# A change to a kernel

A Trainium2 kernel in Tile for eight cores. Each change is traced through the code before it is run; then its result is given, and at the end why.

## The inputs

From the reference program:

~~~python
D_MODEL = 2048
BATCH = 1
SEQ = 512
DEPTH = 1
GRID_W = 64
HEAD_DIM = 128
N_Q_HEADS = 8
N_KV_HEADS = 2
Q_PER_KV = N_Q_HEADS // N_KV_HEADS
ATTN_W = N_Q_HEADS * HEAD_DIM
KV_W = N_KV_HEADS * HEAD_DIM
ROPE_THETA = 10000.0
Q_BLOCK = 128
HYENA_W = D_MODEL - ATTN_W
HYENA_GROUPS = 8
HYENA_ORDER = 2
SHORT_TAPS = 3
FILTER_EMB = 33
FILTER_HIDDEN = 64
DECAY_TARGET = 1e-2
FAST_DECAY_PCT = 0.3
SLOW_DECAY_PCT = 1.5
IN_W = (HYENA_ORDER + 1) * HYENA_W + ATTN_W + 2 * KV_W + 2 * D_MODEL
D_FF = -(-8 * D_MODEL // (3 * 256)) * 256
EPS = 1e-6
kernel_name = "hybrid_hyena_gqa_gated_encoder"
_drawn_inputs = setup_float32
def setup_float32(seed: int = 0) -> dict:
    key = jax.random.key(0)
    ks = jax.random.split(key, 32)
    f32 = jnp.float32
    def dense(k, shape, fan_in):
        return jax.random.normal(k, (DEPTH,) + shape, f32) * (fan_in ** -0.5)
    def gain(k, n):
        return 1.0 + 0.05 * jax.random.normal(k, (DEPTH, n), f32)
    def small(k, shape):
        return 0.01 * jax.random.normal(k, (DEPTH,) + shape, f32)
    return {
        "x": jax.random.normal(ks[0], (BATCH, SEQ, D_MODEL), f32),
        "mix_norm_g": gain(ks[1], D_MODEL),
        "w_in": dense(ks[2], (D_MODEL, IN_W), D_MODEL),
        "b_gate": small(ks[3], (2 * D_MODEL,)),
        "hy_conv_w": dense(ks[4], (SHORT_TAPS, (HYENA_ORDER + 1) * HYENA_W), SHORT_TAPS),
        "hy_conv_b": small(ks[5], ((HYENA_ORDER + 1) * HYENA_W,)),
        "flt_w1": dense(ks[6], (FILTER_EMB, FILTER_HIDDEN), FILTER_EMB),
        "flt_b1": small(ks[7], (FILTER_HIDDEN,)),
        "flt_w2": dense(ks[8], (FILTER_HIDDEN, FILTER_HIDDEN), FILTER_HIDDEN),
        "flt_b2": small(ks[9], (FILTER_HIDDEN,)),
        "flt_w3": dense(ks[10], (FILTER_HIDDEN, FILTER_HIDDEN), FILTER_HIDDEN),
        "flt_b3": small(ks[11], (FILTER_HIDDEN,)),
        "flt_w4": dense(ks[12], (FILTER_HIDDEN, 2 * HYENA_W), FILTER_HIDDEN),
        "flt_freq": gain(ks[13], FILTER_HIDDEN),
        "hy_bias": jax.random.normal(ks[14], (DEPTH, HYENA_W), f32),
        "q_norm_g": gain(ks[15], HEAD_DIM),
        "k_norm_g": gain(ks[16], HEAD_DIM),
        "w_br_hyena": dense(ks[17], (HYENA_W, D_MODEL), HYENA_W),
        "w_br_attn": dense(ks[18], (ATTN_W, D_MODEL), ATTN_W),
        "w_out": dense(ks[19], (D_MODEL, D_MODEL), D_MODEL),
        "ffn_norm_g": gain(ks[20], D_MODEL),
        "w_ffn_gate": dense(ks[21], (D_MODEL, D_FF), D_MODEL),
        "w_ffn_up": dense(ks[22], (D_MODEL, D_FF), D_MODEL),
        "w_ffn_down": dense(ks[23], (D_FF, D_MODEL), D_FF),
    }
def setup_float32(seed=0):
    import zlib
    import numpy as np
    out = dict(_drawn_inputs(seed))
    spreads = {}
    factors = {'b_gate': 22.102,
     'hy_conv_b': 6.436,
     'flt_b1': 8.0,
     'flt_b2': 8.0,
     'flt_b3': 8.0,
     'flt_freq': 8.0,
     'q_norm_g': 8.0,
     'k_norm_g': 8.0}
    for name, (base, spread) in spreads.items():
        noise = np.random.default_rng([zlib.crc32(name.encode()), seed]).standard_normal(out[name].shape)
        drawn = base * np.exp(spread * noise) if base else spread * noise
        out[name] = __import__('jax').numpy.asarray(drawn.astype(out[name].dtype))
    for name, factor in factors.items():
        out[name] = (out[name] * factor).astype(out[name].dtype)
    return out
def setup_inputs():
    return {k: jnp.asarray(v).astype(jnp.bfloat16) for k, v in setup_float32(0).items()}
~~~

## The kernel

This version passes the check below.

~~~python
import contextlib
import math
import numpy as np
import ml_dtypes
import concourse.bass as bass
from concourse import mybir
BF = mybir.dt.bfloat16
FH = mybir.dt.float16
F32 = mybir.dt.float32
ACT = mybir.ActivationFunctionType
OP = mybir.AluOpType
AX = mybir.AxisListType
ALL8 = ("core_a", "core_b", "hbm")
EPS = 1e-6
def input_shard_spec():
    return {
        "x": (None, ALL8, None),
        "w_br_hyena": (None, None, ALL8),
        "w_br_attn": (None, None, ALL8),
        "w_out": (None, None, ALL8),
        "w_ffn_gate": (None, None, ALL8),
        "w_ffn_up": (None, None, ALL8),
        "w_ffn_down": (None, None, ALL8),
        "ffn_norm_g": (None, ALL8),
        "hy_bias": (None, ALL8),
    }
def _tables():
    n = 512
    f = np.arange(n) + 0.5
    t = np.arange(n)
    fl = f[:256]
    perm = np.concatenate([np.arange(0, n, 2), np.arange(1, n, 2)])
    w4 = 2 * np.pi * np.outer(perm + 0.5, fl) / 1024.0
    wk = 2 * np.pi * np.outer(perm, fl) / 1024.0
    def mat(a):
        q = a.shape[0] // 128
        return a.reshape(q, 128, -1).transpose(1, 0, 2).reshape(128, -1)
    dft = np.stack(
        [mat(np.cos(w4)), mat(np.sin(w4)), mat(np.cos(w4.T)), mat(np.sin(w4.T)), mat(np.cos(wk)), mat(np.sin(wk))], axis=1
    )
    dft = np.ascontiguousarray(dft).astype(ml_dtypes.bfloat16)
    pos = np.arange(n, dtype=np.float64)
    tt = pos / (n - 1)
    fb = np.linspace(1e-4, 15, 16)
    ang = (2.0 * math.pi * pos / n)[:, None] * fb[None, :]
    z = np.concatenate([tt[:, None], np.cos(ang), -np.sin(ang)], axis=-1)
    zT = np.ascontiguousarray(z.T).astype(np.float32)
    maxd = math.log(1e-2) / 0.3
    mind = math.log(1e-2) / 1.5
    deltas = np.abs(np.linspace(mind, maxd, 1024))
    dec = np.exp(-tt[:, None] * deltas[None, :])
    decb = dec.copy()
    decb[0] = 0.0
    d2 = np.stack([dec, decb], axis=1)
    d2 = d2[perm].reshape(4, 128, 2, 8, 128).transpose(3, 1, 0, 2, 4)
    d2 = np.ascontiguousarray(d2).astype(ml_dtypes.bfloat16)
    inv = 10000.0 ** (-np.arange(0, 64, 2) / 64.0)
    row = np.repeat(np.arange(8), 64)
    col = np.tile(np.arange(64), 8)
    ar = row[:, None] * inv[None]
    ac = col[:, None] * inv[None]
    C = np.concatenate([np.cos(ar), np.cos(ar), np.cos(ac), np.cos(ac)], -1)
    S = np.concatenate([-np.sin(ar), np.sin(ar), -np.sin(ac), np.sin(ac)], -1)
    rope = np.stack([C.reshape(4, 128, 128).transpose(1, 0, 2), S.reshape(4, 128, 128).transpose(1, 0, 2)], axis=1)
    tab = np.concatenate([np.eye(128), rope.reshape(128, -1)], axis=1)
    tab = np.ascontiguousarray(tab).astype(np.float16)
    return dft, zT, d2, tab
def kernel(tc, ins, outs):
    nc = tc.nc
    V, S, G, T = nc.vector, nc.scalar, nc.gpsimd, nc.tensor
    out = outs[0]
    pid = nc.partition_id()
    dft_np, zT_np, dec_np, tab_np = _tables()
    dft_d = nc.inline_tensor(dft_np, name="dft_tab")
    zT_d = nc.inline_tensor(zT_np, name="z_tab")
    dec_d = nc.inline_tensor(dec_np, name="dec_tab")
    tab_d = nc.inline_tensor(tab_np, name="half_tab")
    x = ins["x"][0]
    w_in = ins["w_in"][0]
    GR = [list(range(8))]
    es = contextlib.ExitStack()
    with es:
        P = es.enter_context(tc.sbuf_pool(name="persist", bufs=1))
        psM = es.enter_context(tc.psum_pool(name="psM", bufs=4))
        psA = es.enter_context(tc.psum_pool(name="psA", bufs=4))
        xgE = [P.tile([128, 8, 2, 256], BF, name=f"xgE{h}") for h in range(2)]
        ssE = [P.tile([128, 8, 2], F32, name=f"ssE{h}") for h in range(2)]
        tab = P.tile([128, 1152], FH, name="tab")
        idh = tab[:, 0:128]
        rope = tab[:, 128:1152].rearrange("p (m t d) -> p m t d", m=2, t=4)
        idf = P.tile([128, 128], F32, name="idf")
        idb = P.tile([128, 128], BF, name="idb")
        ones_b = P.tile([128, 1], BF, name="ones_b")
        ones_w = P.tile([128, 128], BF, name="ones_w")
        xoT = P.tile([128, 8, 2, 64], BF, name="xoT")
        colf = P.tile([128, 19], F32, name="colf")
        bg = P.tile([128, 4], F32, name="bg")
        cw = colf[:, 0:9].rearrange("p (j g) -> p g j", j=3)
        cb = colf[:, 9:12]
        hb = colf[:, 16:17]
        gf = colf[:, 17:19]
        cc = es.enter_context(contextlib.ExitStack())
        A = cc.enter_context(tc.sbuf_pool(name="phase1", bufs=1))
        hT = A.tile([128, 4, 8, 64, 4], FH, name="hT")
        stE = A.tile([128, 8, 1], F32, name="stE")
        wkv = A.tile([128, 16, 64], BF, name="wkv")
        sA = A.tile([128, 16, 256], BF, name="sA")
        sB = A.tile([128, 16, 256], BF, name="sB")
        wq = sB[:, :, 128:256]
        wh = [sB[:, :, 0:128], sA[:, :, 128:256], sA[:, :, 0:128]]
        wg = [A.tile([128, 16, 256], BF, name=f"wg{g}") for g in range(2)]
        dft = A.tile([128, 4, 1024], BF, name="dft")
        kvr = A.tile([128, 4, 64], FH, name="kvr")
        wbh = A.tile([128, 8, 256], BF, name="wbh")
        wba = A.tile([128, 8, 256], BF, name="wba")
        wo = A.tile([128, 16, 256], BF, name="wo")
        yhE = A.tile([128, 8, 512], BF, name="yhE")
        yaE = A.tile([128, 8, 512], BF, name="yaE")
        mE = [A.tile([128, 8, 2, 256], BF, name=f"mE{h}") for h in range(2)]
        thg = A.tile([128, 4, 512], BF, name="thg")
        yh = A.tile([128, 512], BF, name="yh")
        ya = A.tile([128, 512], BF, name="ya")
        qs = A.tile([128, 4, 128], FH, name="qs")
        qsq = A.tile([128, 4], F32, name="qsq")
        mo = [A.tile([128, 2, 256], BF, name=f"mo{h}") for h in range(2)]
        kvE = A.tile([128, 8, 4, 64], FH, name="kvE")
        h3E = A.tile([64, 8, 64], BF, name="h3E")
        colx = contextlib.ExitStack()
        col = colx.enter_context(
            tc.collective(
                replica_groups=GR,
                shared_outs=[xoT[:], hT[:], stE[:], h3E[:], kvE[:], yhE[:], yaE[:], mE[0][:], mE[1][:], xgE[0][:], xgE[1][:], ssE[0][:], ssE[1][:]],
                sems=20,
            )
        )
        def gather(c, dst, src, sem, pat="R p f -> S p R f", wait=True, kw="repeat"):
            inc = c.remote_dma_broadcast_einops(dst, src, remote_sem=sem, **{kw: pat})
            if wait:
                c.wait_inc(sem, inc, acquire=[dst])
            return inc
        Wp = tc.sbuf_pool(name="work", bufs=1, reuse_waits="tile")
        W = Wp.__enter__()
        xw = W.tile([128, 1024], BF, name="f0")
        sqj = A.tile([128, 1024], BF, name="Rb")
        hw = W.tile([128, 4, 64, 4], FH, name="f2")
        hx = W.tile([128, 8, 2, 64], BF, name="pr")
        def hk(i):
            return i // 4, i % 4, (i % 2) * 8 + (i // 4) * 2 + (i % 4) // 2
        def hmm(out_, w, i):
            a, kk, k = hk(i)
            T.matmul(out_, w[:, k], hT[:, a].rearrange("p r t k -> p k (r t)")[:, kk], start=i == 0, stop=i == 15)
        def hst(out_, w, i, tt):
            a, kk, k = hk(i)
            T.matmul(out_, hT[:, a].rearrange("p r t k -> p k (r t)")[:, kk, tt * 128 : tt * 128 + 128], w[:, k], start=i == 0 and tt == 0, stop=i == 15 and tt == 3)
        def wcols(lo, n):
            return w_in[:, bass.ds(lo, n)].rearrange("(k p) c -> p k c", p=128)
        ET = mybir.EngineType
        es.enter_context(
            tc.manual_schedule(engines={ET.SP, ET.Pool, ET.Activation, ET.DVE, ET.PE})
        )
        pw = P.tile([128, 4], F32, name="pw")
        gx = A.tile([16, 128], BF, name="gx")
        zT = A.tile([33, 64], F32, name="zT")
        w1b = A.tile([33, 64], BF, name="w1b")
        w23b = A.tile([64, 2, 64], BF, name="w23b")
        w4b = A.tile([64, 2, 128], BF, name="w4b")
        fv = A.tile([64, 4], BF, name="fv")
        gqk = A.tile([128, 2, 128], BF, name="gqk")
        gsw = A.tile([128, 2, 128], BF, name="gsw")
        rt = A.tile([128, 2, 2, 4, 128], FH, name="rt")
        rows = A.tile([19, 128], BF, name="rows")
        dec = A.tile([128, 4, 2, 128], BF, name="dec")
        flight = []
        def sp(dst, src, window=3):
            if len(flight) >= window:
                nc.sync.keepalive_nop([nc.sync.lower_ap(flight[-window])])
            nc.sync.dma_start(dst, src)
            flight.append(dst)
        def halves(dst, src, n, window=3):
            sp(dst[:, 0 : n // 2], src[:, 0 : n // 2], window)
            sp(dst[:, n // 2 : n], src[:, n // 2 : n], window)
        G.memset(idb[:], 0.0)
        G.affine_select(
            out=idb[:], in_=idb[:], compare_op=OP.not_equal, fill=1.0, base=0, pattern=[[-1, 128]], channel_multiplier=1
        )
        G.memset(pw[:], -0.5)
        S.dma_start(gx[:], ins["mix_norm_g"][0].rearrange("(k p) -> k p", p=128))
        nc.sync.dma_start(xw[:], x.rearrange("t (h f) -> (t h) f", h=2))
        sp(wq, wcols(3072 + pid * 128, 128))
        G.memset(ones_b[:], 1.0)
        G.memset(ones_w[:], 1.0)
        gxf = A.tile([128, 16], F32, name="gxf")
        w1 = A.tile([33, 64], F32, name="w1")
        w23 = A.tile([64, 2, 64], F32, name="w23")
        fvf = A.tile([64, 4], F32, name="fvf")
        fsc = A.tile([64, 1], F32, name="fsc")
        st = A.tile([128, 1], F32, name="st")
        r1 = A.tile([128, 4], F32, name="r1")
        jq = A.tile([128, 128], BF, name="jq")
        Rb = A.tile([128, 512], F32, name="Rb")
        MAG = 12582912.0
        mlp_h = [zT]
        def mlp(l):
            pf = psA.tile([64, 64], F32, name="pf", tag="aux")
            T.matmul(pf[:], w1[:] if l == 0 else w23[:, l - 1], mlp_h[0][:], start=True, stop=True)
            v = A.tile([64, 64], F32, name="fvt")
            n = A.tile([64, 64], F32, name="fnt")
            V.tensor_scalar(v[:], pf[:], fvf[:, l : l + 1], fsc[:], OP.add, OP.mult)
            V.tensor_scalar(n[:], v[:], MAG, -MAG, OP.add, OP.add)
            V.tensor_tensor(v[:], v[:], n[:], OP.subtract)
            h = A.tile([64, 64], BF if l == 2 else F32, name=f"fh{l}")
            S.activation(h[:], v[:], ACT.Sin, scale=6.283185)
            mlp_h[0] = h
        wz = A.tile([128, 512], BF, name="yh")
        V.memset(wz[:], 0.0)
        def warm(n):
            pz_ = psA.tile([128, 512], F32, name="pwarm", tag="aux")
            for _ in range(n):
                T.matmul(pz_[:], wz[:, 0:128], wz[:], start=True, stop=True)
        warm(4)
        S.activation(st[0:1], pw[0:1, 0:1], ACT.Square)
        S.activation(sqj[:], xw[:], ACT.Square, accum_out=st[:])
        V.tensor_copy(idf[:], idb[:])
        i2 = A.tile([128, 64], F32, name="i2")
        V.tensor_tensor(i2[:], idf[:, 0:128:2], idf[:, 1:128:2], OP.add)
        pgx = psA.tile([128, 16], BF, name="pgx", tag="aux")
        pts = []
        for a in range(2):
            pt = psA.tile([128, 4, 128], BF, name="pt", tag="aux")
            for q in range(4):
                T.transpose(pt[:, q], xw[:, (a * 4 + q) * 128 : (a * 4 + q + 1) * 128], idb[:])
            pts.append(pt)
            if a == 0:
                T.transpose(pgx[:], gx[:], idb[0:16, 0:16])
        V.tensor_copy(gxf[:], pgx[:])
        for a in range(2):
            gv = gxf[:].rearrange("p (h j) -> p j h", h=2)[:, 4 * a : 4 * a + 4]
            for b in range(2):
                V.tensor_tensor(
                    hw[:, 2 * a + b].rearrange("p t (j h) -> p j h t", h=2),
                    pts[a][:, 2 * b : 2 * b + 2].rearrange("p j (t h) -> p j h t", h=2),
                    gv[:, 2 * b : 2 * b + 2].unsqueeze(3).to_broadcast([128, 2, 2, 64]),
                    OP.mult,
                )
        for a in range(2):
            for h in range(2):
                S.copy(
                    hx[:, h * 4 + 2 * a : h * 4 + 2 * a + 2].rearrange("p s c t -> p (s c) t"),
                    pts[a][:].rearrange("p j (t h) -> p j h t", h=2)[:, :, h],
                )
        def gather_x(a):
            gather(col, hT[:, a], hw[:, a], col.sems[14 + a], "R p t k -> S p R t k")
        gather(col, stE[:], st[:], col.sems[18], "R p f -> S p R f")
        gather_x(0)
        gather_x(1)
        nc.sync.keepalive_nop([nc.sync.lower_ap(hw[:, 1])])
        sp(wkv[:], wcols(4096 + pid * 64, 64))
        nc.sync.keepalive_nop([nc.sync.lower_ap(wkv[:])])
        for a in range(2):
            for h in range(2):
                k0 = h * 8 + a * 4
                sp(wh[2][:, k0 : k0 + 4], wcols(2048 + pid * 128, 128)[:, k0 : k0 + 4], 4)
        halves(wh[1], wcols(1024 + pid * 128, 128), 16, 6)
        halves(wh[0], wcols(pid * 128, 128), 16)
        sp(tab[:], tab_d[:, :])
        halves(wg[0], wcols(4608 + pid * 256, 256), 16)
        sp(dec[:], dec_d[bass.ds(pid, 1)].rearrange("o p a b c -> (o p) a b c"))
        S.dma_start(zT[:], zT_d[:, bass.ds(pid * 64, 64)])
        S.dma_start(w1b[:], ins["flt_w1"][0])
        S.dma_start(w23b[:, 0], ins["flt_w2"][0])
        S.dma_start(w23b[:, 1], ins["flt_w3"][0])
        warm(4)
        pss_ = psA.tile([64, 8], F32, name="pss_", tag="aux")
        T.matmul(pss_[:], i2[:], stE[:].rearrange("p r o -> p (r o)"), start=True, stop=True)
        warm(3)
        rv = A.tile([64, 16], F32, name="rv")
        V.tensor_scalar(rv[:, 0:8], pss_[:], 1.0 / 2048, EPS, OP.mult, OP.add)
        G.tensor_tensor(rv[:, 8:16], rv[:, 0:8], pw[0:64, 0:1].to_broadcast([64, 8]), OP.pow)
        gather_x(2)
        gather_x(3)
        pr_ = bass.ds(pid * 128, 128)
        G.dma_start(rows[0:9], ins["hy_conv_w"][0].rearrange("j (g c) -> (j g) c", g=3)[:, pr_])
        G.dma_start(rows[9:12], ins["hy_conv_b"][0].rearrange("(g c) -> g c", g=3)[:, pr_])
        for q, nm in enumerate(["flt_b1", "flt_b2", "flt_b3", "flt_freq"]):
            G.dma_start(fv[:, q : q + 1], ins[nm][0].rearrange("(p o) -> p o", o=1))
        for g in range(2):
            G.dma_start(
                rows[12 + 2 * g : 14 + 2 * g],
                ins["b_gate"][0:1, bass.ds(g * 2048 + pid * 256, 256)].rearrange("o (c p) -> (o c) p", p=128),
            )
        G.dma_start(rows[16:17], ins["hy_bias"][:, :])
        G.dma_start(rows[17:19], ins["ffn_norm_g"].rearrange("o (c p) -> (o c) p", p=128))
        G.dma_start(gqk[:, 0], ins["q_norm_g"][0:1, :].to_broadcast([128, 128]))
        G.dma_start(gqk[:, 1], ins["k_norm_g"][0:1, :].to_broadcast([128, 128]))
        G.dma_start(w4b[:], ins["flt_w4"][0].rearrange("k (j c) -> k j c", j=2)[:, :, bass.ds(pid * 128, 128)])
        rh = A.tile([64, 2, 8], BF, name="rh")
        V.tensor_copy(rh[:, 0], rv[:, 8:16])
        V.tensor_tensor(rh[:, 1], rv[:, 8:16], rh[:, 0], OP.subtract)
        D = A.tile([128, 2, 512], BF, name="m01")
        for q in range(2):
            V.tensor_tensor(
                D[0:64, q].rearrange("p (r t) -> p r t", r=8),
                idb[0:64, 0:64].unsqueeze(1).to_broadcast([64, 8, 64]),
                rh[:, q].unsqueeze(2).to_broadcast([64, 8, 64]),
                OP.mult,
            )
        pq4 = psM.tile([128, 4, 128], F32, name="pq4", tag="mm")
        pkv4 = psM.tile([128, 4, 64], F32, name="pkv4", tag="mm")
        def qkv(dst, w, a):
            for tt in range(4):
                for i in range(4 * a, 4 * a + 4):
                    hst(dst[:, tt], w, i, tt)
        qkv(pq4, wq, 0)
        qkv(pq4, wq, 1)
        pr1 = psA.tile([128, 4], F32, name="pr1", tag="aux")
        for t4 in range(4):
            for q in range(2):
                T.matmul(pr1[:, t4 : t4 + 1], D[0:64, q, t4 * 128 : t4 * 128 + 128], ones_b[0:64], start=q == 0, stop=q == 1)
        V.tensor_copy(r1[:], pr1[:])
        pRb = psA.tile([128, 512], F32, name="pRb", tag="aux")
        for q in range(2):
            T.matmul(pRb[:], ones_w[0:64], D[0:64, q], start=q == 0, stop=q == 1)
        S.copy(Rb[:], pRb[:])
        qkv(pkv4, wkv, 0)
        qkv(pkv4, wkv, 1)
        qkv(pq4, wq, 2)
        qkv(pkv4, wkv, 2)
        qkv(pq4, wq, 3)
        qkv(pkv4, wkv, 3)
        V.tensor_tensor(kvr[:], pkv4[:], r1[:].unsqueeze(2).to_broadcast([128, 4, 64]), OP.mult)
        V.tensor_tensor(qs[:], pq4[:], r1[:].unsqueeze(2).to_broadcast([128, 4, 128]), OP.mult)
        for tt in range(4):
            S.activation(jq[:], qs[:, tt], ACT.Square, accum_out=qsq[:, tt : tt + 1])
        V.tensor_copy(w1[:], w1b[:])
        V.tensor_copy(fvf[:], fv[:])
        V.tensor_scalar(fsc[:], fvf[:, 3:4], 1.0 / (2.0 * math.pi), None, OP.mult)
        V.tensor_copy(w23[:], w23b[:])
        gather(col, kvE[:], kvr[:], col.sems[0], "R p t d -> S p R t d")
        dk = W.tile([128, 4, 1024], BF, name="dk")
        sp(dft[:, 0:2], dft_d[:, 0:2])
        sp(dk[:, 0:2], dft_d[:, 4:6])
        sp(dft[:, 2:4], dft_d[:, 2:4])
        halves(wg[1], wcols(4608 + 2048 + pid * 256, 256), 16)
        halves(wba, ins["w_br_attn"][0].rearrange("(k p) c -> p k c", p=128), 8)
        halves(wbh, ins["w_br_hyena"][0].rearrange("(k p) c -> p k c", p=128), 8)
        halves(wo, ins["w_out"][0].rearrange("(k p) c -> p k c", p=128), 16)
        rq = W.tile([128, 4], F32, name="rq")
        V.tensor_scalar(rq[:], qsq[:], 1.0 / 128, EPS, OP.mult, OP.add)
        G.tensor_tensor(rq[:], rq[:], pw[:, 0:4], OP.pow)
        V.tensor_scalar(rq[:], rq[:], 128.0**-0.5, None, OP.mult)
        uc = {}
        def hyena_mm(g, mid=None):
            ph = psM.tile([128, 512], F32, name="ph", tag="mm")
            for i in range(16):
                if i == 8 and mid is not None:
                    mid()
                hmm(ph[:], wh[g], i)
            return ph
        def hyena_conv(g, ph):
            up = W.tile([128, 514], FH, name=f"up{g % 2}")
            G.memset(up[:, 0:1], 0.0)
            G.memset(up[:, 513:514], 0.0)
            V.tensor_tensor(up[:, 1:513], ph[:], Rb[:], OP.mult)
            ac = W.tile([128, 512], F32, name="ac")
            S.activation(ac[:], up[:, 1:513], ACT.Identity, bias=cb[:, g : g + 1], scale=cw[:, g, 1:2])
            return up, ac
        def hyena_taps(g, up, ac, E=V):
            E.scalar_tensor_tensor(ac[:], up[:, 0:512], cw[:, g, 0:1], ac[:], OP.mult, OP.add)
            u = W.tile([128, 512], BF, name=f"u{g}")
            E.scalar_tensor_tensor(u[:], up[:, 2:514], cw[:, g, 2:3], ac[:], OP.mult, OP.add)
            uc[g] = u
        def rope_tables(a):
            gv = gqk[:, a].rearrange("p (a s d) -> p a s d", a=2, s=2)
            pv = gsw[:, a].rearrange("p (a s d) -> p a s d", a=2, s=2)
            for q in range(2):
                V.tensor_copy(pv[:, :, q], gv[:, :, 1 - q])
            V.tensor_tensor(rt[:, a, 0], rope[:, 0], gqk[:, a].unsqueeze(1).to_broadcast([128, 4, 128]), OP.mult)
            V.tensor_tensor(rt[:, a, 1], rope[:, 1], gsw[:, a].unsqueeze(1).to_broadcast([128, 4, 128]), OP.mult)
        def rope_apply(src, tab_, dst):
            t0 = W.tile([128, 4, 128], FH, name="rp0")
            t1 = W.tile([128, 4, 128], FH, name="rp1")
            V.tensor_tensor(t0[:], src[:], tab_[:, 0], OP.mult)
            sv = src[:].rearrange("p t (a s d) -> p (t a) s d", a=2, s=2)
            tv = tab_[:, 1].rearrange("p t (a s d) -> p (t a) s d", a=2, s=2)
            ov = t1[:].rearrange("p t (a s d) -> p (t a) s d", a=2, s=2)
            for q in range(2):
                V.tensor_tensor(ov[:, :, q], sv[:, :, 1 - q], tv[:, :, q], OP.mult)
            V.tensor_tensor(dst[:], t0[:], t1[:], OP.add)
        def head_transpose(src, dst, eng):
            pt = psA.tile([128, 4, 128], FH, name="ptq", tag="aux")
            for t4 in range(4):
                T.transpose(pt[:, t4], src[:, t4], idh)
            if eng is S:
                S.copy(dst[:], pt[:].rearrange("p a b -> p (a b)"))
            else:
                V.tensor_copy(dst[:], pt[:].rearrange("p a b -> p (a b)"))
        def gate_mm(g, c, mid=None):
            pg = psM.tile([128, 512], F32, name="pg", tag="mm")
            for i in range(16):
                if i == 8 and mid is not None:
                    mid()
                hmm(pg[:], wg[g][:, :, c * 128 : (c + 1) * 128], i)
            return pg
        def gate_evac(g, c, pg, defer=False):
            j = 2 * g + c
            tg = W.tile([128, 512], F32, name="f0")
            V.tensor_tensor(tg[:], pg[:], Rb[:], OP.mult)
            if defer:
                return tg, j
            gate_tanh(tg, j)
        def gate_tanh(tg, j):
            S.activation(thg[:, j], tg[:], ACT.Tanh, bias=bg[:, j : j + 1], scale=0.5)
        def tsel(q):
            lo = 256 * (q % 2) + q // 2
            return slice(lo, lo + 255, 2)
        def spectrum(pU, tabs, src):
            for p in range(2):
                for fc in range(2):
                    for j in range(2):
                        T.matmul(
                            pU[:, p, fc],
                            tabs[:, (2 * p + j) * 256 + fc * 128 : (2 * p + j) * 256 + fc * 128 + 128],
                            src[:, 2 * p + j],
                            start=j == 0,
                            stop=j == 1,
                        )
        def fold(E, dst, src):
            E.tensor_tensor(dst[:, :, 0], src[:, :, 0], src[:, :, 1], OP.add)
            E.tensor_tensor(dst[:, :, 1], src[:, :, 0], src[:, :, 1], OP.subtract)
        ph2 = hyena_mm(2, lambda: mlp(0))
        prow = psA.tile([128, 19], BF, name="prow", tag="aux")
        T.transpose(prow[:], rows[:], idb[0:19, 0:19])
        V.tensor_copy(colf[:], prow[:])
        V.tensor_scalar(bg[:], colf[:, 12:16], 0.5, None, OP.mult)
        mlp(1)
        up2 = hyena_conv(2, ph2)
        ph1 = hyena_mm(1, lambda: mlp(2))
        gather(col, h3E[:], mlp_h[0][:], col.sems[7])
        gather(col, xoT[:], hx[:], col.sems[19], "R p S c t -> S p R c t", kw="rearrange")
        hyena_taps(2, *up2)
        up1 = hyena_conv(1, ph1)
        rope_tables(0)
        hyena_taps(1, *up1)
        z = W.tile([128, 512], BF, name="z")
        V.tensor_tensor(z[:], uc[2][:], uc[1][:], OP.mult)
        rope_tables(1)
        bz = W.tile([128, 512], F32, name="bz")
        G.tensor_scalar(bz[:], z[:], hb, None, OP.mult)
        qr = W.tile([128, 4, 128], FH, name="qr")
        rope_apply(qs, rt[:, 0], qr)
        ph0 = hyena_mm(0)
        g2 = V.snap((pid // 4) * 2)
        ko = W.tile([128, 4, 128], FH, name="ko")
        vo = W.tile([128, 4, 128], FH, name="vo")
        V.tensor_copy(ko[:].rearrange("p t (r d) -> p r t d", r=2), kvE[:, bass.ds(g2, 2)])
        V.tensor_copy(vo[:].rearrange("p t (r d) -> p r t d", r=2), kvE[:, bass.ds(g2 + 4, 2)])
        ksq = W.tile([128, 4], F32, name="ksq")
        for t4 in range(4):
            S.activation(jq[:], ko[:, t4], ACT.Square, accum_out=ksq[:, t4 : t4 + 1])
        V.tensor_scalar(ksq[:], ksq[:], 1.0 / 128, EPS, OP.mult, OP.add)
        G.tensor_tensor(ksq[:], ksq[:], pw[:, 0:4], OP.pow)
        zt = W.tile([128, 4, 128], BF, name="zt")
        pz = psA.tile([128, 4, 128], BF, name="pz", tag="aux")
        for t4 in range(4):
            T.transpose(pz[:, t4], z[:, tsel(t4)], idb[:])
        S.copy(zt[:], pz[:])
        up0 = hyena_conv(0, ph0)
        pg0 = gate_mm(0, 0)
        qT = W.tile([128, 512], FH, name="qT")
        kT = W.tile([128, 512], FH, name="kT")
        head_transpose(qr, qT, S)
        h3 = h3E[:].rearrange("p r t -> p (r t)")
        kr = W.tile([128, 4, 2, 128], BF, name="f0")
        ka = W.tile([128, 8, 2, 128], BF, name="pT")[:, 0:4]
        for t4 in range(4):
            pk = psA.tile([128, 256], F32, name="pk", tag="aux")
            T.matmul(pk[:], h3[:, tsel(t4)], w4b[:].rearrange("p a b -> p (a b)"), start=True, stop=True)
            V.tensor_tensor(kr[:, t4].rearrange("p a b -> p (a b)"), pk[:], dec[:, t4].rearrange("p a b -> p (a b)"), OP.mult)
        S.activation(ka, kr[:], ACT.Abs)
        ed = W.tile([128, 2, 4, 128], BF, name="f2")
        V.tensor_tensor(ed[:, 0], kr[:, :, 0], kr[:, :, 1], OP.add)
        V.tensor_tensor(ed[:, 1], kr[:, :, 1], kr[:, :, 0], OP.subtract)
        for t4 in range(4):
            V.tensor_scalar(ko[:, t4], ko[:, t4], ksq[:, t4 : t4 + 1], None, OP.mult)
        kro = W.tile([128, 4, 128], FH, name="kro")
        rope_apply(ko, rt[:, 1], kro)
        gate_evac(0, 0, pg0)
        hyena_taps(0, *up0)
        pg1 = gate_mm(0, 1)
        head_transpose(kro, kT, S)
        U = W.tile([128, 2, 2, 256], BF, name="U")
        Ue = dk[:, 2].rearrange("p (m e f) -> p m e f", m=2, e=2)
        for m in range(2):
            pU = psA.tile([128, 2, 2, 128], F32, name="pU", tag="aux")
            spectrum(pU, dft[:, m], zt)
            S.copy(Ue[:, m], pU[:].rearrange("p a b c -> p a (b c)"))
        fold(G, U, Ue)
        mx = W.tile([128, 4], F32, name="mx")
        sm = W.tile([128, 4], F32, name="sm")
        ri = W.tile([128, 4], F32, name="ri")
        pr = W.tile([128, 4, 512], FH, name="pr")
        dgr = W.tile([128, 4, 128], FH, name="ko")
        invn = W.tile([128, 1], F32, name="invn")
        Kf = W.tile([128, 2, 2, 256], BF, name="Kf")
        Ke = dk[:, 3].rearrange("p (m e f) -> p m e f", m=2, e=2)
        pS, pK = [], []
        pn = psM.tile([128, 1], F32, name="pn", tag="mm")
        def score(t4):
            pS.append(psA.tile([128, 512], F32, name="pS", tag="aux"))
            T.matmul(pS[t4][:], qT[:, t4 * 128 : (t4 + 1) * 128], kT[:], start=True, stop=True)
        for m in range(2):
            score(2 * m)
            score(2 * m + 1)
            if m == 0:
                for t4 in range(4):
                    for a in range(2):
                        T.matmul(pn[:], ka[:, t4, a], ones_b[:], start=(t4 == 0 and a == 0), stop=(t4 == 3 and a == 1))
            pK.append(psM.tile([128, 2, 2, 128], F32, name="pK", tag="mm"))
            spectrum(pK[m], dk[:, m], ed[:, m])
        pg2 = gate_mm(1, 0)
        def soft_exp(t4):
            c1 = slice(t4, t4 + 1)
            V.tensor_tensor(mx[:, c1], mx[:, c1], rq[:, c1], OP.mult)
            S.activation(pr[:, t4], pS[t4][:], ACT.Exp, bias=mx[:, c1], scale=rq[:, c1], accum_out=sm[:, c1])
            if t4 in (1, 2):
                S.copy(Ke[:, t4 - 1], pK[t4 - 1][:].rearrange("p a b c -> p a (b c)"))
        for t4 in range(4):
            V.tensor_reduce(mx[:, t4 : t4 + 1], pS[t4][:], AX.X, OP.max, negate=True)
            if t4 > 0:
                soft_exp(t4 - 1)
            if t4 == 1:
                tg1 = gate_evac(0, 1, pg1, defer=True)
        V.tensor_scalar(invn[:], pn[:], 512.0, None, OP.mult)
        soft_exp(3)
        gate_tanh(*tg1)
        V.reciprocal(invn[:], invn[:])
        V.reciprocal(ri[:, 0:1], sm[:, 0:1])
        for t4 in range(4):
            if t4 < 3:
                V.reciprocal(ri[:, t4 + 1 : t4 + 2], sm[:, t4 + 1 : t4 + 2])
            V.tensor_scalar(dgr[:, t4], idh, ri[:, t4 : t4 + 1], None, OP.mult)
        fold(V, Kf, Ke)
        Y = W.tile([128, 8, 2, 256], BF, name="dk")
        pT = W.tile([128, 4, 512], FH, name="pT")
        for kc in range(4):
            pp = psA.tile([128, 512], F32, name="pp", tag="aux")
            for t4 in range(4):
                T.matmul(
                    pp[:, t4 * 128 : (t4 + 1) * 128],
                    pr[:, t4, kc * 128 : (kc + 1) * 128],
                    dgr[:, t4],
                    start=True,
                    stop=True,
                )
            if kc % 2:
                V.tensor_copy(pT[:, kc], pp[:])
            else:
                S.copy(pT[:, kc], pp[:])
        V.tensor_tensor(Y[:, 2], U[:, 0], Kf[:, 0], OP.mult)
        V.tensor_tensor(Y[:, 3], U[:, 1], Kf[:, 1], OP.mult)
        V.tensor_tensor(Y[:, 0], Y[:, 2], Y[:, 3], OP.add)
        V.tensor_tensor(Y[:, 4], U[:, 1], Kf[:, 0], OP.mult)
        V.tensor_tensor(Y[:, 5], U[:, 0], Kf[:, 1], OP.mult)
        V.tensor_tensor(Y[:, 1], Y[:, 4], Y[:, 5], OP.subtract)
        Yf = Y[:, 6:8]
        V.tensor_tensor(Yf[:, 0], Y[:, 0:2, 0], Y[:, 0:2, 1], OP.add)
        V.tensor_tensor(Yf[:, 1], Y[:, 0:2, 0], Y[:, 0:2, 1], OP.subtract)
        pY = psA.tile([128, 512], F32, name="pY", tag="aux")
        for kc in range(4):
            T.matmul(pY[:], vo[:, kc], pT[:, kc], start=kc == 0, stop=kc == 3)
        S.copy(ya[:], pY[:])
        gather(col, yaE[:], ya[:], col.sems[1])
        pC = psA.tile([128, 2, 256], F32, name="pC", tag="aux")
        def inverse():
            for p in range(2):
                for m in range(2):
                    for fc in range(2):
                        T.matmul(
                            pC[:, p],
                            Yf[:, p, m, fc * 128 : fc * 128 + 128],
                            dft[:, 2 + m, fc * 512 + p * 256 : fc * 512 + p * 256 + 256],
                            start=m == 0 and fc == 0,
                            stop=m == 1 and fc == 1,
                        )
        pg3 = gate_mm(1, 1, inverse)
        bzv = bz[:].rearrange("p (t e) -> p e t", e=2)
        V.scalar_tensor_tensor(bzv, pC[:], invn[:], bzv, OP.mult, OP.add)
        V.tensor_tensor(yh[:], bz[:], uc[0][:], OP.mult)
        gather(col, yhE[:], yh[:], col.sems[2])
        gate_evac(1, 0, pg2)
        gate_evac(1, 1, pg3)
        Wp.__exit__(None, None, None)
        wgv = ins["w_ffn_gate"][0].rearrange("(k p) c -> p k c", p=128)
        wuv = ins["w_ffn_up"][0].rearrange("(k p) c -> p k c", p=128)
        gw = [A.tile([128, 16, 256], BF, name="sA"), A.tile([128, 16, 256], BF, name="wg0")]
        uw = [A.tile([128, 16, 256], BF, name="sB"), A.tile([128, 16, 256], BF, name="wg1")]
        halves(gw[0], wgv[:, :, 0:256], 16)
        halves(uw[0], wuv[:, :, 0:256], 16)
        def late(dst, src, q, after):
            nc.sync.keepalive_nop([nc.sync.lower_ap(after)])
            sp(dst[:, 8 * q : 8 * q + 8], src[:, 8 * q : 8 * q + 8, 256:512])
        late(gw[1], wgv, 0, ya[:])
        late(gw[1], wgv, 1, yhE[:])
        mid = tc.sbuf_pool(name="mid", bufs=1, reuse_waits="tile")
        mid_ = mid.__enter__()
        m0 = mid_.tile([128, 4, 256], F32, name="m0")
        m1 = mid_.tile([128, 4, 256], F32, name="m1")
        hc = [(hf, c) for hf in range(2) for c in range(2)]
        for q, (hf, c) in enumerate(hc):
            ts_ = slice(hf * 256, hf * 256 + 256)
            pa = psM.tile([128, 256], F32, name="pa", tag="mm")
            for k in range(8):
                T.matmul(pa[:], wba[:, k, c * 128 : (c + 1) * 128], yaE[:, k, ts_], start=k == 0, stop=k == 7)
            V.scalar_tensor_tensor(m0[:, q], thg[:, 2 + c, ts_], 1.0, pa[:], OP.add, OP.mult)
        for q, (hf, c) in enumerate(hc):
            ts_ = slice(hf * 256, hf * 256 + 256)
            pb = psM.tile([128, 256], F32, name="pb", tag="mm")
            for k in range(8):
                T.matmul(pb[:], wbh[:, k, c * 128 : (c + 1) * 128], yhE[:, k, ts_], start=k == 0, stop=k == 7)
            V.scalar_tensor_tensor(m1[:, q], thg[:, c, ts_], 1.0, pb[:], OP.add, OP.mult)
            V.tensor_tensor(mo[hf][:, c], m0[:, q], m1[:, q], OP.add)
            gather(col, mE[hf][:, :, c], mo[hf][:, c], col.sems[3 + 2 * hf + c])
        mid.__exit__(None, None, None)
        x1h = P.tile([128, 2, 512], BF, name="x1h")
        sqs = []
        ssos = []
        def stats(hf):
            pss = psA.tile([128, 2], F32, name="pss", tag="aux")
            for b in range(2):
                for c in range(2):
                    T.matmul(
                        pss[:, b : b + 1], sqs[hf][c][:, b * 128 : b * 128 + 128], ones_b[:], start=c == 0, stop=c == 1
                    )
            sso = P.tile([128, 2], F32, name=f"sso{hf}")
            V.tensor_copy(sso[:], pss[:])
            ssos.append(sso)
            gather(col, ssE[hf][:], sso[:], col.sems[12 + hf], "R p f -> S p R f")
        R2 = [A.tile([128, 256], F32, name=n) for n in ("qs", "ya")]
        xgb = A.tile([128, 2, 2, 256], BF, name="wkv")
        x1b = A.tile([128, 2, 256], F32, name="Rb")
        for hf in range(2):
            ts_ = slice(hf * 256, hf * 256 + 256)
            xg = xgb[:, hf]
            sqs.append([])
            for c in range(2):
                po = psM.tile([128, 256], F32, name="po", tag="mm")
                for k in range(16):
                    T.matmul(
                        po[:], wo[:, 2 * (k % 8) + k // 8, c * 128 : (c + 1) * 128], mE[hf][:, k % 8, k // 8], start=k == 0, stop=k == 15
                    )
                if hf == 1 and c == 0:
                    stats(0)
                x1 = x1b[:, c]
                V.scalar_tensor_tensor(
                    x1.rearrange("p (r t) -> p r t", r=4),
                    po[:].rearrange("p (r t) -> p r t", r=4),
                    0.5,
                    xoT[:, 4 * hf : 4 * hf + 4, c],
                    OP.mult,
                    OP.add,
                )
                V.tensor_scalar(xg[:, c], x1, gf[:, c : c + 1], None, OP.mult)
                gather(col, xgE[hf][:, :, c], xg[:, c], col.sems[8 + 2 * hf + c])
                sq = P.tile([128, 256], BF, name=f"sq{c}")
                S.activation(sq[:], x1, ACT.Square)
                sqs[hf].append(sq)
                V.tensor_copy(x1h[:, c, ts_], x1)
        def proj(w, lo, hf):
            p = psM.tile([128, 256], F32, name="pf2", tag="mm")
            for k in range(16):
                T.matmul(
                    p[:], w[:, 2 * (k % 8) + k // 8, lo : lo + 128], xgE[hf][:, k % 8, k // 8], start=k == 0, stop=k == 15
                )
            return p
        dgs = []
        def norm_scale(hf):
            rs = P.tile([128, 4], F32, name=f"rs{hf}")
            V.tensor_reduce(rs[:, 0:2], ssE[hf][:].rearrange("p r t -> p t r"), AX.X, OP.add)
            V.tensor_scalar(rs[:, 0:2], rs[:, 0:2], 1.0 / 2048, EPS, OP.mult, OP.add)
            G.tensor_tensor(rs[:, 2:4], rs[:, 0:2], pw[:, 0:2], OP.pow)
            rb = P.tile([128, 2], BF, name=f"rb{hf}")
            V.tensor_copy(rb[:], rs[:, 2:4])
            V.tensor_tensor(rs[:, 0:2], rs[:, 2:4], rb[:], OP.subtract)
            V.tensor_copy(rs[:, 2:4], rb[:])
            dg = A.tile([128, 2, 2, 128], BF, name="m01")
            for b in range(2):
                V.tensor_scalar(dg[:, b, 0], idb[:], rs[:, 2 + b : 3 + b], None, OP.mult)
                V.tensor_scalar(dg[:, b, 1], idb[:], rs[:, b : b + 1], None, OP.mult)
            dgs.append(dg)
        late(uw[1], wuv, 0, xgE[0][:, :, 1])
        late(uw[1], wuv, 1, xgE[1][:, :, 1])
        first = proj(gw[0], 0, 0)
        norm_scale(0)
        stats(1)
        spg = P.tile([1, 2], F32, name="spg")
        sp(spg[:], ssos[1][0:1, :])
        colx.close()
        B = es.enter_context(tc.sbuf_pool(name="phase2", bufs=1, reuse_waits="tile"))
        wd = B.tile([128, 44, 256], BF, name="wd")
        gt = A.tile([128, 16, 512], BF, name="hT")
        gw.append(gt[:, :, 0:256])
        uw.append(gt[:, :, 256:384])
        hid = [
            [A.tile([128, 8, 2, 256], BF, name=n) for n in ("yhE", "yaE")],
            [A.tile([128, 8, 2, 256], BF, name=n) for n in ("mE0", "mE1")],
        ]
        hid[0].append(A.tile([128, 8, 1, 256], BF, name="wbh"))
        hid[1].append(A.tile([128, 8, 1, 256], BF, name="wba"))
        hmx = [B.tile([128, 9, 256], BF, name=f"hmx{h}") for h in range(2)]
        oE = [A.tile([128, 2, 8, 256], BF, name=n) for n in ("dft", "wo")]
        for lo, w, dst in ((512, wgv, gt[:, :, 0:192]), (512, wuv, gt[:, :, 256:384]), (640, wuv, gt[:, :, 192:256])):
            n = dst.shape[2]
            for q in range(2):
                sp(dst[:, 8 * q : 8 * q + 8], w[:, 8 * q : 8 * q + 8, lo : lo + n])
        wdv = ins["w_ffn_down"][0].rearrange("(r q) c -> r q c", r=8)
        for r in range(8):
            sp(wd[:, r * 5 : r * 5 + 5], wdv[r, 0:640].rearrange("(c p) n -> p c n", p=128))
        for q in range(2):
            sp(
                wd[q * 64 : q * 64 + 64, 40:44],
                ins["w_ffn_down"][0].rearrange("(j s q) c -> s q j c", j=4, s=2)[q, 640:704],
            )
        c2 = es.enter_context(
            tc.collective(
                replica_groups=GR,
                shared_outs=[t[:] for t in hid[0] + hid[1] + hmx + oE],
                sems=12,
            )
        )
        def norm_bcast(hf):
            pR = psA.tile([128, 2, 128], F32, name="pR", tag="aux")
            for b in range(2):
                for q in range(2):
                    T.matmul(pR[:, b], ones_w[:], dgs[hf][:, b, q], start=q == 0, stop=q == 1)
            V.tensor_copy(R2[hf][:], pR[:].rearrange("p b t -> p (b t)"))
        ho = [A.tile([128, 8, 256], BF, name=n) for n in ("kvE", "thg")]
        def pair(c, hf, p=None):
            if p is None:
                p = proj(gw[c // 2], (c % 2) * 128, hf)
            else:
                p2 = proj(uw[0], 0, hf)
                norm_bcast(0)
            t = B.tile([128, 256], F32, name=f"ft{c % 2}")
            V.tensor_tensor(t[:], p[:], R2[hf][:], OP.mult)
            s = B.tile([128, 256], F32, name=f"fs{c % 2}")
            S.activation(s[:], t[:], ACT.Silu)
            p = p2 if (c, hf) == (0, 0) else proj(uw[c // 2], (c % 2) * 128, hf)
            u = B.tile([128, 256], F32, name=f"fu{c % 2}")
            V.tensor_tensor(u[:], p[:], R2[hf][:], OP.mult)
            V.tensor_tensor(ho[hf][:, c], u[:], s[:], OP.mult)
        def mixed(hf):
            p = proj(gw[2], 128, hf)
            mx4 = A.tile([128, 4, 256], F32, name="rt")
            t = mx4[0:64, 0]
            V.tensor_tensor(t, p[0:64], R2[hf][0:64], OP.mult)
            s = mx4[:, 1]
            S.activation(s[0:64], t, ACT.Silu)
            S.activation(s[64:128], t, ACT.Silu)
            u = mx4[:, 2]
            V.tensor_tensor(u[64:128], p[64:128], R2[hf][64:128], OP.mult)
            V.tensor_tensor(u[0:64], p[64:128], R2[hf][64:128], OP.mult)
            V.tensor_tensor(ho[hf][:, 5], u, s, OP.mult)
        for j in range(3):
            for hf in range(2):
                if j == 0 and hf == 1:
                    norm_bcast(1)
                sem = c2.sems[3 * hf + j]
                pair(2 * j, hf, first if (j, hf) == (0, 0) else None)
                if j == 0 and hf == 0:
                    norm_scale(1)
                if j < 2:
                    pair(2 * j + 1, hf)
                    gather(c2, hid[hf][j][:], ho[hf][:, 2 * j : 2 * j + 2], sem, "R p c f -> S p R c f")
                else:
                    mixed(hf)
                    i1 = gather(c2, hid[hf][2][:], ho[hf][:, 4:5], sem, "R p c f -> S p R c f", wait=False)
                    i2 = gather(c2, hmx[hf][0:64, 1:9], ho[hf][0:64, 5], sem, "R p f -> S p R f", wait=False)
                    i3 = gather(c2, hmx[hf][64:128, 0:8], ho[hf][64:128, 5], sem, "R p f -> S p R f", wait=False)
                    c2.wait_inc(sem, i1 + i2 + i3, acquire=[hid[hf][2][:], hmx[hf][:]])
        def down(hf, b, lo, n, oo):
            tl = slice(b * 128, b * 128 + 128)
            tg = slice(hf * 256 + b * 128, hf * 256 + b * 128 + 128)
            p = psM.tile([128, n], F32, name="pd", tag="mm")
            cs = slice(lo, lo + n)
            first = True
            for c in range(5):
                for r in range(8):
                    T.matmul(p[:], hid[hf][c // 2][:, r, c % 2, tl], wd[:, r * 5 + c, cs], start=first, stop=False)
                    first = False
            for j in range(4):
                T.matmul(p[:], hmx[hf][:, 2 * j + 1, tl], wd[:, 40 + j, cs], start=False, stop=False)
            for c in range(n // 128):
                T.matmul(
                    p[:, c * 128 : c * 128 + 128],
                    x1h[:, lo // 128 + c, tg],
                    idb[:],
                    start=False,
                    stop=c == n // 128 - 1,
                )
            V.tensor_copy(oo[:, cs], p[:])
        for hf in range(2):
            for b in range(2):
                oo = B.tile([128, 256], BF, name=f"oo{b}")
                ns = 2 if hf == 1 and b == 1 else 1
                w = 256 // ns
                dst = oE[hf][:, b]
                t0 = hf * 256 + b * 128
                orow = out[0, t0 : t0 + 128, :].rearrange("p (r c) -> p r c", r=8)
                parts = [(0, 0, 128)] if ns == 1 else [(0, 0, 128), (1, 0, 64), (1, 64, 128)]
                for i, (q, p0, p1) in enumerate(parts):
                    if p0 == 0:
                        down(hf, b, q * w, w, oo)
                    gather(
                        c2,
                        dst[p0:p1, :, q * w : q * w + w],
                        oo[p0:p1, q * w : q * w + w],
                        c2.sems[6 + hf * 2 + b + i],
                        "R p c -> S p R c",
                    )
                    if ns == 1:
                        nc.sync.dma_start(orow, dst)
                    elif q == 1:
                        eng = nc.sync if p0 == 0 else nc.scalar
                        eng.dma_start(orow[p0:p1], dst[p0:p1])
~~~

## The check

Each version is built for the chip and then run in the instruction-level simulator with its race detector on. The run must end, and the outputs must be finite and agree with the reference within bounds. A version can fail by a data race, a semaphore race, a deadlock, NaN or inf, wrong values, a read of memory that it has not written, or a refusal by the build. The simulator fills memory that was never written with NaN and refuses most reads of bytes that still belong to an earlier tile. Tile gives a tile its slot at its first write; tiles of one tag take their slots in the order in which the code first writes them, while other ready work may be reordered; a deadlock over slots is found when the kernel is built.

## Change 1, to the kernel above

~~~diff
--- before.py
+++ after.py
@@ -708,6 +708,7 @@
         hid[1].append(A.tile([128, 8, 1, 256], BF, name="wba"))
         hmx = [B.tile([128, 9, 256], BF, name=f"hmx{h}") for h in range(2)]
         oE = [A.tile([128, 2, 8, 256], BF, name=n) for n in ("dft", "wo")]
+        oL = A.tile([128, 8, 256], BF, name="rt")
         for lo, w, dst in ((512, wgv, gt[:, :, 0:192]), (512, wuv, gt[:, :, 256:384]), (640, wuv, gt[:, :, 192:256])):
             n = dst.shape[2]
             for q in range(2):
@@ -723,7 +724,7 @@
         c2 = es.enter_context(
             tc.collective(
                 replica_groups=GR,
-                shared_outs=[t[:] for t in hid[0] + hid[1] + hmx + oE],
+                shared_outs=[t[:] for t in hid[0] + hid[1] + hmx + oE + [oL]],
                 sems=12,
             )
         )
@@ -801,24 +802,41 @@
         for hf in range(2):
             for b in range(2):
                 oo = B.tile([128, 256], BF, name=f"oo{b}")
-                ns = 2 if hf == 1 and b == 1 else 1
-                w = 256 // ns
                 dst = oE[hf][:, b]
                 t0 = hf * 256 + b * 128
-                orow = out[0, t0 : t0 + 128, :].rearrange("p (r c) -> p r c", r=8)
-                parts = [(0, 0, 128)] if ns == 1 else [(0, 0, 128), (1, 0, 64), (1, 64, 128)]
-                for i, (q, p0, p1) in enumerate(parts):
-                    if p0 == 0:
-                        down(hf, b, q * w, w, oo)
-                    gather(
-                        c2,
-                        dst[p0:p1, :, q * w : q * w + w],
-                        oo[p0:p1, q * w : q * w + w],
-                        c2.sems[6 + hf * 2 + b + i],
-                        "R p c -> S p R c",
-                    )
-                    if ns == 1:
-                        nc.sync.dma_start(orow, dst)
-                    elif q == 1:
-                        eng = nc.sync if p0 == 0 else nc.scalar
-                        eng.dma_start(orow[p0:p1], dst[p0:p1])
+                if hf == 0 or b == 0:
+                    down(hf, b, 0, 256, oo)
+                    gather(c2, dst, oo[:], c2.sems[6 + hf * 2 + b], "R p c -> S p R c")
+                    nc.sync.dma_start(out[0, t0 : t0 + 128, :].rearrange("p (r c) -> p r c", r=8), dst)
+        oT = B.tile([128, 2, 2, 64], BF, name="oT")
+        of = B.tile([64, 2, 256], BF, name="of")
+        fin = [oE[1][0:64, 1], oL[0:64]]
+        def down_t(th, c, mid=None):
+            p = psM.tile([128, 64], F32, name="pdt", tag="mm")
+            tl = slice(128 + th * 64, 192 + th * 64)
+            cs = slice(c * 128, c * 128 + 128)
+            for n in range(44):
+                if n == 12 and mid is not None:
+                    mid()
+                if n < 40:
+                    q, r = n // 8, n % 8
+                    T.matmul(p[:], wd[:, r * 5 + q, cs], hid[1][q // 2][:, r, q % 2, tl], start=n == 0, stop=False)
+                else:
+                    T.matmul(p[:], wd[:, n, cs], hmx[1][:, 2 * (n - 40) + 1, tl], start=False, stop=n == 43)
+            V.tensor_tensor(oT[:, th, c], p[:], x1h[:, c, 384 + th * 64 : 448 + th * 64], OP.add)
+        def turn(th, c):
+            pt = psA.tile([64, 128], BF, name="pto", tag="aux")
+            T.transpose(pt[:], oT[:, th, c], idb[:])
+            V.tensor_copy(of[:, th, c * 128 : c * 128 + 128], pt[:])
+        def send(th):
+            gather(c2, fin[th], of[:, th], c2.sems[9 + th], "R p c -> S p R c")
+            t0 = 384 + th * 64
+            nc.sync.dma_start(out[0, t0 : t0 + 64, :].rearrange("p (r c) -> p r c", r=8), fin[th])
+        def turn_send(th):
+            turn(th, 1)
+            send(th)
+        down_t(0, 0)
+        down_t(0, 1, lambda: turn(0, 0))
+        down_t(1, 0, lambda: turn_send(0))
+        down_t(1, 1, lambda: turn(1, 0))
+        turn_send(1)
~~~

### Trace

1. The hunks, in order.
   - Hunk 1 adds `oL = A.tile([128, 8, 256], BF, name="rt")`: pool A, tag `rt`, bufs=1, 8·256·2 = 4096 bytes.
   - Hunk 2 adds `oL` to the `shared_outs` of collective `c2`, still with `sems=12`.
   - Hunk 3 keeps three output blocks as before: (0,0), (0,1) and (1,0), on sems 6, 7 and 8.
   - It replaces block (1,1) by `down_t`, `turn` and `send`. These use new B tiles `oT` and `of`, PSUM tags `mm` (`pdt`) and `aux` (`pto`), sems 9 and 10, and destinations `fin[0] = oE[1][0:64, 1]` and `fin[1] = oL[0:64]`.

2. Tag `rt` first. Its tenants, in code order:
   - `rt = A.tile([128, 2, 2, 4, 128], FH, name="rt")`, 2048·2 = 4096 bytes, last read by `rope_apply(ko, rt[:, 1], kro)`.
   - `oL`, 4096 bytes.
   - In `mixed(hf)`, `mx4 = A.tile([128, 4, 256], F32, name="rt")`, 4·256·4 = 4096 bytes, created for hf=0 and again for hf=1.

   All fit one slot in size, and there is exactly one slot. Question: which of `oL` and `mx4` holds it first? The tile() call does not decide it; the first write does.

3. The places that can count as a write of `oL` are the `tc.collective(...)` entry, which names `oL[:]` in `shared_outs`, and the last gather `gather(c2, fin[th], of[:, th], c2.sems[9 + th], ...)` with th=1.

   A shared output is written by eight cores at times that the local core does not choose. The printed code has no separate "ready" call before a gather: `gather` only calls `remote_dma_broadcast_einops` and then `wait_inc`. So the promise to peers that the buffer is free has to be made where the outputs are listed, at the entry. For `hid[0]`, on the tags `yhE` and `yaE`, the same entry must also come after the old tiles are released, or a peer's write could land on data still being read. The entry therefore claims these buffers, and `oL` takes slot `rt` there, after the original `rt` tile is released.

4. Followed forward from that claim:
   - `oL` stays live until its last accessor, `nc.sync.dma_start(out[...], fin[1])` in `send(1)`.
   - The loop `for j in range(3)` reaches j=2, hf=0 and calls `mixed(0)`. Its first write is `V.tensor_tensor(t, p[0:64], R2[hf][0:64], OP.mult)` into `mx4[0:64, 0]`, which needs slot `rt`.
   - That slot is free only once `send(1)` has read `oL`.
   - `send(1)` sends `of[:, 1]`, made by `turn(1, 0)` and `turn(1, 1)` from `oT`, made by `down_t(1, c)`.
   - `down_t` reads `hmx[1][:, 2 * (n - 40) + 1, tl]` for n = 40..43. This is filled by the gathers of `ho[1][:, 5]`, written at the end of `mixed(1)`, which comes after `mixed(0)` on the Vector queue.

   So `mx4` waits for `oL`'s release, and `oL`'s release waits for `mx4`. With bufs=1 there is no second slot.

5. Test of the opposite reading: if the entry were no write, `oL`'s first write would be the gather in `send(1)`, after both `mx4` tiles. Peers would then be ordered by data: a peer sends `oL` only after receiving every core's `ho[1][:, 5]`, whose producer had finished reading `mx4`. That order would be sound, and the slot would pass `rt`, `mx4`, `mx4`, `oL`. How the collective claims its outputs is not in the printed lines, so this reading is not excluded. Do the existing outputs decide it? `oE` (`dft`, `wo`), `hid` (`yhE`, `yaE`, `mE0`, `mE1`, `wbh`, `wba`) and `hmx` have no tenant of their tag between the entry and the gather. `oL` is the first output with one, so the passing code gives no evidence that a late claim works.

6. Values of `down_t`. `T.matmul(p[:], wd[:, r * 5 + q, cs], hid[1][q // 2][:, r, q % 2, tl])` contracts 128 partitions and gives 128 output features by 64 tokens.
   - First trip: n=0, q=0, r=0, `start=True`.
   - Middle trip: n=20, q=2, r=4, `wd` index 22, `hid[1][1][:, 4, 0]`.
   - Last of the 40: n=39, q=4, r=7, `wd` index 39, `hid[1][2][:, 7, 0]`, and that tile has one column block.
   - n=43: `wd[:, 43]`, `hmx[1][:, 7]`, `stop=True`.

   The operands pair with the same indices as in `down`. `hmx` 1, 3, 5 and 7 lie in both written ranges, `[0:64, 1:9]` and `[64:128, 0:8]`. Tokens are 128+64th within the half, and the residual is `x1h[:, c, 384 + 64*th : 448 + 64*th]`. This closes.

7. Engine legality. The add has one PSUM input (`p`) and one SBUF input, as the Trainium skill requires of VectorE, and writes SBUF. The transpose takes `oT[:, th, c]`, 128 by 64, to `pt` [64, 128] in bf16, the input's dtype, contiguous and of even length. `V.tensor_copy` reads bf16 from PSUM, which is legal.

8. PSUM. `turn` runs inside the next `down_t` group after n=11. `pt` is in the `aux` pool and `p` in `mm`, so the transpose's clearing of written bits, which the Trainium skill confines to one bank, cannot touch the open group. Each of the two pools has four buffers, and every tile is evacuated by an instruction already issued.

9. Order of `oT` and `of`. `oT[:, 0, 0]` is written after `down_t(0, 0)` and read in the middle of `down_t(0, 1)`; `turn_send(0)` runs within `down_t(1, 0)`, after `oT[:, 0, 1]` exists. Both halves of `of[:, th]` are written before `send(th)`. `fin[0]` and `oL[0:64]` have shape [64, 8, 256], matching "S p R c". Nothing is unwritten.

10. Semaphores. The j loop uses 0..5, the three blocks 6, 7 and 8, the new sends 9 and 10. All are below 12 and each has one gather. The removed sem 11 takes its wait with it. No race here.

11. Space. Pool B becomes `wd` 22528 + `hmx` 9216 + `ft`/`fs`/`fu` 6144 + `oo` 1024 + `oT` 512 + `of` 1024 = 40448 bytes. Pool W, closed before B opens, took about 44000 bytes above the same A. `oL` adds no bytes, since tag `rt` already has 4096. The build has room.

12. Weighing. Arithmetic, shapes, semaphores and space all close. The one fault is the slot cycle on `rt`: `oL` is claimed when `c2` opens and kept to the last output DMA, while `mx4`, needed to produce that output, wants the same single slot. If the claim is at the entry, the cycle is certain on every schedule and is found at build. It fails to arise only if an output is claimed at its gather. The forecast is a deadlock over slots.

Verdict before the run: it deadlocks (chance of passing: 20 in 100).

### Result

The version deadlocked.

~~~text
concourse.bass_interp.DeadlockException: Deadlock detected!
Tile rt_1629 (needed by I-1630, InstTensorTensor from kernel.py::756) is waiting for a slot of tag 'rt' (without tag= or offset=, a tile's tag is its name) of pool 'phase1' (bufs=1); all of that tag's slots are held by rt_1190.
Tile pd_1710 (needed by I-1711, InstMatmult from kernel.py::789) is waiting for a slot of tag 'mm' of pool 'psM' (bufs=4); all of that tag's slots are held by pf2_1612, pf2_1640, pf2_1661, pf2_1681.
If the tiles on a line above must be live at the same time, raise bufs= for their tag or give some of them another tag.
Core 0, ins I-1631, InstActivation from kernel.py::758 deadlocked waiting for instruction I-1630, InstTensorTensor from kernel.py::756 to complete in instruction I-1631
Core 0, ins I-1632, InstActivation from kernel.py::759 deadlocked waiting for instruction I-1630, InstTensorTensor from kernel.py::756 to complete in instruction I-1632
Core 0, ins I-1632, InstActivation from kernel.py::759 deadlocked waiting for instruction I-1631, InstActivation from kernel.py::758 to start in instruction I-1632
Core 0, ins I-1633, InstTensorTensor from kernel.py::761 deadlocked waiting for instruction I-1630, InstTensorTensor from kernel.py::756 to start in instruction I-1633
Core 0, ins I-1634, InstTensorTensor from kernel.py::762 deadlocked waiting for instruction I-1633, InstTensorTensor from kernel.py::761 to start in instruction I-1634
Core 0, ins I-1634, InstTensorTensor from kernel.py::762 deadlocked waiting for instruction I-1630, InstTensorTensor from kernel.py::756 to start in instruction I-1634
Core 0, ins I-1635, InstTensorTensor from kernel.py::763 deadlocked waiting for instruction I-1634, InstTensorTensor from kernel.py::762 to complete in instruction I-1635
Core 0, ins I-1635, InstTensorTensor from kernel.py::763 deadlocked waiting for instruction I-1631, InstActivation from kernel.py::758 to complete in instruction I-1635
[cut]
~~~

## Trying a fix

Steps 3 and 4 already found this fault. The message's first slot line confirms them: rt_1629 waits for phase1's one `rt` slot, held by rt_1190, likely `oL`. The `pd_1710` line follows from it. Private `mx4` needs its own storage; moved to pool B, it leaves `oL` on `rt` throughout.

~~~diff
--- before.py
+++ after.py
@@ -752,5 +752,5 @@
         def mixed(hf):
             p = proj(gw[2], 128, hf)
-            mx4 = A.tile([128, 4, 256], F32, name="rt")
+            mx4 = B.tile([128, 3, 256], F32, name="mx4")
             t = mx4[0:64, 0]
             V.tensor_tensor(t, p[0:64], R2[hf][0:64], OP.mult)
~~~

After the patch `oL` is the last tenant of `rt`, so keeping it from the opening of `c2` to its output DMA blocks nobody. `mixed` indexes only blocks 0 to 2, so three suffice. Pool B grows by 3072 bytes to 43520, below the roughly 44000 that pool W occupied. The two `mx4` tiles follow one another in one slot. The remaining risk is a fault in the new transposes or sends that the deadlock hid; the trace's steps 6 to 10 make that unlikely. Chance of passing: 87 in 100.

The patched version passed the check.

The run confirms that with `mx4` off the tag the build finishes and the outputs agree; it was simulated, not run on a chip. It also bears out "likely `oL`", a reading that the message leaves open. The patch cures the fault and keeps the whole change, for 3072 bytes more in pool B. The code shows another place, untested: the three blocks could reuse the `ft1`, `fs1` and `fu1` tags of that pool.

## Why change 1 failed

A tile in a collective's `shared_outs` holds its slot from the collective's entry at least to its last reader, so no tile that this reader depends on may be first written in the same single slot between the two. The early claim comes from the runs: the build stopped while both tiles shared the tag, and passed once the scratch tile alone had left it. Before the change no shared output used `rt`.

On a chip. The build stops while the instructions are being ordered, so no program exists and nothing reaches a chip.

The trace in hindsight. The forecast was right, by the real cause. Step 4 decided it. Step 3 rested on a guess, that entering the collective claims its outputs, and step 5 said that the printed lines do not settle it; the runs settle it in favour of the early claim.

Step 8 is false in "every tile is evacuated by an instruction already issued": four tiles hold `mm` while their evacuation stands behind the blocked write, though this follows from the same cycle. Its "`turn` runs inside the next `down_t` group after n=11" is false for `turn(1, 1)`, which `turn_send(1)` runs after the last group has ended; this does no harm. Step 10 is false in "each has one gather": for j=2, sems 2 and 5 each take three gathers, whose counts `c2.wait_inc(sem, i1 + i2 + i3, ...)` adds up; those lines are unchanged, and the miscount plays no part in the failure. The other numbers recount: 4096 bytes for each tenant of `rt`, 40448 bytes for pool B before the repair, 43520 in the patched version.

To carry over. When a new shared output of a collective takes the tag of an existing single-slot tile, check whether any tile of that tag is first written between the collective's entry and the output's last read, and whether that read depends on it.
